# A change to a kernel

A Trainium2 kernel in Tile for eight cores. Each change is traced through the code before it is run; then its result is given, and at the end why.

## The inputs

From the reference program:

~~~python
D_MODEL = 2048
BATCH = 1
SEQ = 128
DEPTH = 1
DEC_BATCH = 1
DEC_SEQ = 128
PAST_LEN = 128
GRID_W = 64
NA_HEADS = 8
HEAD_DIM = 128
NA_WIDTH = NA_HEADS * HEAD_DIM
FOURIER_GROUPS = 4
FOURIER_GROUP_DIM = 256
FOURIER_WIDTH = FOURIER_GROUPS * FOURIER_GROUP_DIM
WIN_ROWS_MAX = 8
WIN_COLS = 16
N_GROUPS = 4
EXPERTS_PER_GROUP = 4
N_EXPERTS = N_GROUPS * EXPERTS_PER_GROUP
TOP_K_FINE = 2
EXPERT_HIDDEN = 512
N_MOD = 6
IN_WIDTH = FOURIER_WIDTH + 3 * NA_WIDTH + 2 * D_MODEL
Q_BLOCK = 128
EPS = 1e-6
NEG_INF = -1e30
kernel_name = "hybrid_fnet_natten_hmoe_diffusion_step"
_drawn_inputs = setup_float32
def setup_float32(seed: int = 0) -> dict:
    key = jax.random.key(0)
    ks = jax.random.split(key, 24)
    f32 = jnp.float32
    def nrm(k, shape, scale):
        return jax.random.normal(k, shape, f32) * scale
    cache_shape = (DEC_BATCH, DEPTH, PAST_LEN, NA_HEADS, HEAD_DIM)
    return {
        "x_prompt": nrm(ks[0], (BATCH, SEQ, D_MODEL), 1.0),
        "x_sample": nrm(ks[1], (DEC_BATCH, DEC_SEQ, D_MODEL), 1.0),
        "cache_k_ctx": nrm(ks[2], cache_shape, 1.0),
        "cache_v_ctx": nrm(ks[3], cache_shape, 1.0),
        "c": nrm(ks[4], (DEC_BATCH, D_MODEL), 1.0),
        "c_ctx": nrm(ks[5], (D_MODEL,), 1.0),
        "norm1_g": 1.0 + nrm(ks[6], (DEPTH, D_MODEL), 0.02),
        "norm2_g": 1.0 + nrm(ks[7], (DEPTH, D_MODEL), 0.02),
        "w_ada": nrm(ks[8], (DEPTH, D_MODEL, N_MOD * D_MODEL), 0.5 * D_MODEL ** -0.5),
        "b_ada": nrm(ks[9], (DEPTH, N_MOD * D_MODEL), 0.01),
        "w_in": nrm(ks[10], (DEPTH, D_MODEL, IN_WIDTH), D_MODEL ** -0.5),
        "b_in": nrm(ks[11], (DEPTH, IN_WIDTH), 0.01),
        "w_fourier": nrm(ks[12], (DEPTH, FOURIER_WIDTH, D_MODEL), FOURIER_WIDTH ** -0.5),
        "w_na_o": nrm(ks[13], (DEPTH, NA_WIDTH, D_MODEL), NA_WIDTH ** -0.5),
        "rpb": nrm(ks[14], (DEPTH, NA_HEADS, 2 * WIN_ROWS_MAX - 1, 2 * WIN_COLS - 1), 0.02),
        "w_out": nrm(ks[15], (DEPTH, D_MODEL, D_MODEL), D_MODEL ** -0.5),
        "w_router_group": nrm(ks[16], (DEPTH, D_MODEL, N_GROUPS), D_MODEL ** -0.5),
        "b_router_group": nrm(ks[17], (DEPTH, N_GROUPS), 0.01),
        "w_router_expert": nrm(ks[18], (DEPTH, D_MODEL, N_EXPERTS), D_MODEL ** -0.5),
        "b_router_expert": nrm(ks[19], (DEPTH, N_EXPERTS), 0.01),
        "w_exp_gate": nrm(ks[20], (DEPTH, N_EXPERTS, D_MODEL, EXPERT_HIDDEN), D_MODEL ** -0.5),
        "w_exp_up": nrm(ks[21], (DEPTH, N_EXPERTS, D_MODEL, EXPERT_HIDDEN), D_MODEL ** -0.5),
        "w_exp_down": nrm(ks[22], (DEPTH, N_EXPERTS, EXPERT_HIDDEN, D_MODEL), EXPERT_HIDDEN ** -0.5),
        "final_norm_g": 1.0 + nrm(ks[23], (D_MODEL,), 0.02),
    }
def setup_float32(seed=0):
    import zlib
    import numpy as np
    out = dict(_drawn_inputs(seed))
    spreads = {}
    factors = {'cache_k_ctx': 2.994,
     'norm1_g': 2.919,
     'norm2_g': 6.919,
     'b_ada': 4.295,
     'b_in': 6.191,
     'rpb': 8.0,
     'b_router_group': 8.0,
     'b_router_expert': 8.0,
     'final_norm_g': 2.877}
    for name, (base, spread) in spreads.items():
        noise = np.random.default_rng([zlib.crc32(name.encode()), seed]).standard_normal(out[name].shape)
        drawn = base * np.exp(spread * noise) if base else spread * noise
        out[name] = __import__('jax').numpy.asarray(drawn.astype(out[name].dtype))
    for name, factor in factors.items():
        out[name] = (out[name] * factor).astype(out[name].dtype)
    return out
def setup_inputs():
    return {k: jnp.asarray(v).astype(jnp.bfloat16) for k, v in setup_float32(0).items()}
~~~

## The kernel

This version passes the check below.

~~~python
import numpy as np
import ml_dtypes
import concourse.bass as bass
from concourse.libnrt import TRN2_NUM_CORES_PER_NODE, PhysicalAddress, logical_to_physical_core_id
from concourse.replica_groups import get_dma_mask_from_physical
from concourse import mybir
BF = mybir.dt.bfloat16
F32 = mybir.dt.float32
F16 = mybir.dt.float16
I32 = mybir.dt.int32
AF = mybir.ActivationFunctionType
OP = mybir.AluOpType
AX = mybir.AxisListType
RG = [list(range(8))]
ALL = ("core_a", "core_b", "hbm")
D = 2048
CAP = 64
EPS = 1e-6
DEPTH = 4
def input_shard_spec():
    return {
        "cache_k_ctx": (None, None, None, ALL, None),
        "cache_v_ctx": (None, None, None, ALL, None),
        "w_fourier": (None, None, ALL),
        "w_na_o": (None, None, ALL),
        "rpb": (None, ALL, None, None),
        "w_out": (None, None, ALL),
        "w_router_group": (None, ALL, None),
        "w_router_expert": (None, ALL, None),
        "w_exp_gate": (None, ALL, None, None),
        "w_exp_up": (None, ALL, None, None),
        "w_exp_down": (None, ALL, None, None),
        "final_norm_g": (ALL,),
    }
def _consts():
    n = np.arange(128)
    ang = 2 * np.pi * np.outer(n, n) / 128.0
    cn, sn = np.cos(ang) / np.sqrt(128.0), np.sin(ang) / np.sqrt(128.0)
    k2 = np.arange(256)
    ang2 = 2 * np.pi * np.outer(k2, k2) / 256.0
    cd, sd = np.cos(ang2) / 16.0, np.sin(ang2) / 16.0
    ident = np.eye(128)
    tri = (n[:, None] < n[None, :]).astype(np.float64)
    ones = np.ones((128, 128))
    iota = np.broadcast_to(np.arange(CAP)[None, :] - 256, (128, CAP))
    flip = np.zeros((128, 128))
    flip[n, 127 - n] = 1.0
    eb = np.zeros((128, 2, 64))
    for b in range(2):
        eb[:, b, b] = eb[:, b, 32 + b] = 1.0
    eb = eb.reshape(128, 128)
    i4 = np.broadcast_to(np.arange(4)[None, :], (128, 4))
    pick = np.zeros((128, 40))
    for b in range(2):
        for i in range(20):
            pick[32 * b + i, 20 * b + i] = 1.0
    dft = [cn, -sn]
    for r in range(8):
        lo = (r % 2) * 128
        for h in range(2):
            dft += [m[h * 128:(h + 1) * 128, lo:lo + 128] for m in (cd, sd)]
    return (
        np.concatenate([ident, tri, ones, flip, iota, eb, i4, pick], axis=1).astype(ml_dtypes.bfloat16),
        np.concatenate(dft, axis=1).astype(np.float16),
    )
def kernel(tc, ins, outs):
    nc = tc.nc
    V, S, G, T = nc.vector, nc.scalar, nc.gpsimd, nc.tensor
    cb_np, cd_np = _consts()
    consts = nc.inline_tensor(cb_np, name="kconsts")
    dftc = nc.inline_tensor(cd_np, name="kdft")
    with (
        tc.sbuf_pool(name="sb", bufs=1) as sb,
        tc.sbuf_pool(name="wp", bufs=1) as wp,
        tc.psum_pool(name="pacc", bufs=5) as pacc,
        tc.psum_pool(name="ptr", bufs=2) as ptr,
        tc.psum_pool(name="pjk", bufs=1) as pjk,
        tc.manual_schedule(),
    ):
        def acc(shape, dt=F32):
            return pacc.tile(shape, dt, name="acc", tag="acc")
        def trp(shape, dt=BF):
            return ptr.tile(shape, dt, name="tr", tag="tr")
        def st(shape, dt, name):
            return sb.tile(shape, dt, name=name)
        def big(name, tag, dt=BF, n=4096):
            return sb.tile([128, n], dt, name=name, tag=tag, bufs=1)
        def t2(name):
            return sb.tile([128, 2, 256], F32, name=name, tag="t2", bufs=7)
        junk_ps = pjk.tile([128, 512], F32, name="junk_ps")
        def warm_pe(n, mov):
            for _ in range(n):
                T.matmul(out=junk_ps[:], lhsT=ident, rhs=mov, start=True, stop=True)
        wd_hist = []
        def wload(out, in_, cut=2):
            n = out.shape[1]
            for lo, hi in ((0, n * (cut - 1) // cut), (n * (cut - 1) // cut, n)):
                d = nc.sync.dma_start(out=out[:, lo:hi], in_=in_[:, lo:hi])
                if len(wd_hist) >= DEPTH:
                    tc.add_manual_dep(
                        d.ins, wd_hist[-DEPTH].ins.name,
                        mybir.DependencyInfo(mybir.DependencyClass.Sync, mybir.DependencyReason.DATA),
                        reason="throttle",
                    )
                wd_hist.append(d)
        def w8():
            return wp.tile([128, 4096], BF, name="w8", tag="w8", bufs=12)
        def bcast(c, k, dst, src):
            return c.remote_dma_broadcast_einops(dst, src, remote_sem=c.sems[k], repeat="R p f -> S p R f")
        def p2p(c, arm, peer, sem, out, in_):
            rank = arm.logical % 8
            here, there = (logical_to_physical_core_id(arm.logical - rank + r) for r in (rank, peer))
            mask, to = get_dma_mask_from_physical(here, there), PhysicalAddress.from_phys(there)
            c.remote_dma(out, in_, remote_sem=sem, pid=to.pnc, routing_id=to.rid, dma_engine_mask=mask)
            return bin(mask).count("1")
        def to_rank0(c, arm, sem, slot, mine):
            rank = arm.logical % 8
            p2p(c, arm, 0, sem, slot(rank), mine)
            phys = [logical_to_physical_core_id(arm.logical - rank + r) for r in range(8)]
            return sum(bin(get_dma_mask_from_physical(p, phys[0])).count("1") for p in phys) if rank == 0 else 0
        mod1 = st([128, 8, 2, 2, 2], F32, "mod1")
        sAll = st([128, 8, 596], BF, "sAll")
        fAll = sAll[:, :, 0:256].bitcast(F16)
        naAll = sb.tile([128, 8, 256], F16, name="naAll", tag="na", bufs=1)
        mAll = big("mAll", "eM", F16).rearrange("p (r f) -> p r f", r=8)
        mod3 = st([128, 8, 5], F32, "mod3")
        mod5 = st([128, 8, 2, 2], F32, "mod5")
        pairIn = st([128, 5, 256], F16, "pairIn")
        C1 = tc.collective(replica_groups=RG, shared_outs=[mod1[:], naAll[:], mAll, sAll[:], mod3[:], mod5[:], pairIn[:]], sems=10)
        cc = C1.__enter__()
        cst = st([128, 684 + CAP], BF, "cst")
        c_in = st([128, 2, 16], BF, "c_in")
        x_sb = big("x", "eA").rearrange("p (b n) -> p b n", b=2)
        wload(x_sb[:, 0, :], ins["x_prompt"][0])
        wload(x_sb[:, 1, :], ins["x_sample"][0])
        S.dma_start(out=c_in[:, 0, :], in_=ins["c_ctx"].rearrange("(p j) -> p j", j=16))
        S.dma_start(out=c_in[:, 1, :], in_=ins["c"][0].rearrange("(p j) -> p j", j=16))
        S.dma_start(out=cst[:], in_=consts[:, :])
        ident, tri, ones, flip = (cst[:, i * 128:(i + 1) * 128] for i in range(4))
        iota = cst[:, 512:512 + CAP]
        ebm = cst[:, 512 + CAP:640 + CAP].rearrange("p (b m) -> p b m", b=2)
        i4c = cst[:, 640 + CAP:644 + CAP]
        pick = cst[0:64, 644 + CAP:684 + CAP]
        b_in, b_ada = ins["b_in"], ins["b_ada"]
        rows = st([96, 2, 128], BF, "rows")
        mhalf = st([128, 2], F32, "mhalf")
        warm = st([128, 2], F32, "warm")
        V.memset(mhalf[:], -0.5)
        epst = st([128, 1], F32, "epst")
        V.memset(epst[:], EPS)
        V.memset(warm[:], 1.0)
        pad = st([128, 2, 2, 8], F32, "pad")
        mx = st([128, 2, 2, 8], F32, "mx")
        mi = st([128, 2, 2, 8], mybir.dt.uint32, "mi")
        V.memset(pad[:], -3.0e38)
        G.dma_start(out=rows[0:96, 0, :], in_=b_ada[0].rearrange("(r c) -> r c", c=128))
        G.tensor_tensor(out=warm[:], in0=warm[:], in1=mhalf[:], op=OP.pow)
        pid = nc.partition_id()
        par, two = pid % 2, pid // 2
        wada = {}
        def load_ada(s):
            t = w8().rearrange("p (j n) -> p j n", j=16)
            src = ins["w_ada"][0, :, 2048 * s:2048 * (s + 1)][:, bass.ds(pid * 256, 256)].rearrange("(p j) n -> p j n", p=128)
            for h in range(2):
                wload(t[:, h * 8:(h + 1) * 8], src[:, h * 8:(h + 1) * 8])
            wada[s] = t
        load_ada(1)
        load_ada(0)
        cdf = st([128, 768], F16, "cdf")
        Cn, nSn, CSr = cdf[:, 0:128], cdf[:, 128:256], cdf[:, 256:768]
        bvrow = st([1, 256], BF, "bvrow")
        brr = st([128, 20], BF, "brr")
        gfb = st([128, 256], BF, "gfb")
        wr = st([128, 2, 20], BF, "wr")
        kc_n = st([128, 128], BF, "kc_n")
        vc = st([128, 128], BF, "vc")
        rpbw = st([128, 128], BF, "rpbw")
        G.dma_start(out=rows[64:80, 1, :], in_=ins["norm1_g"][0].rearrange("(h c) -> h c", h=16))
        G.dma_start(out=rows[0:64, 1, :], in_=b_in[0].rearrange("(r c) -> r c", c=128))
        G.dma_start(out=rows[80:96, 1, :], in_=ins["norm2_g"][0].rearrange("(h c) -> h c", h=16))
        G.dma_start(out=cdf[:, 0:256], in_=dftc[:, 0:256])
        G.dma_start(out=cdf[:, 256:768], in_=dftc[:, 256:][:, bass.ds(pid * 512, 512)])
        G.dma_start(out=bvrow[:], in_=b_in[0:1, 3072:4096][:, bass.ds(two * 256, 256)])
        G.dma_start(out=kc_n[:], in_=ins["cache_k_ctx"][0, 0, :, 0, :])
        rt = ins["rpb"]
        rt = rt.tensor if hasattr(rt, "tensor") else rt
        for r in range(2):
            src = bass.AP(rt, (6 + r) * 31 + 15 - 63, [[1, 64], [31, 2], [1, 64]])
            nc.sync.dma_start(out=rpbw[r * 64:(r + 1) * 64].rearrange("p (a k) -> p a k", a=2), in_=src)
        nc.sync.dma_start(out=vc[:], in_=ins["cache_v_ctx"][0, 0, :, 0, :])
        w_in = ins["w_in"]
        wi = {}
        pair = None
        for i, nm in ((0, "u"), (2, "k"), (1, "q"), (3, "v")):
            if pair is None:
                pair = w8()
                t, keep = pair[:, 0:2048], pair
            else:
                t, keep = pair[:, 2048:4096], None
            pair = keep
            t = t.rearrange("p (j n) -> p j n", j=8)
            src = w_in[0, bass.ds(par * 1024, 1024), 1024 * i:1024 * (i + 1)][:, bass.ds(two * 256, 256)].rearrange("(j p) n -> p j n", p=128)
            wload(t, src)
            wi[nm] = t
        nc.sync.dma_start(out=wr[:, :, 0:4], in_=ins["w_router_group"][0].rearrange("(h p) n -> p h n", h=2))
        nc.sync.dma_start(out=wr[:, :, 4:20], in_=ins["w_router_expert"][0].rearrange("(h p) n -> p h n", h=2))
        for i, nm in ((0, "ga"), (1, "gb")):
            t = w8().rearrange("p (j n) -> p j n", j=16)
            for h in range(2):
                rows_ = bass.ds(par * 1024, 1024) if h == 0 else bass.ds(1024 - par * 1024, 1024)
                src = w_in[0, rows_, 4096 + 2048 * i:6144 + 2048 * i][:, bass.ds(pid * 256, 256)].rearrange("(j p) n -> p j n", p=128)
                wload(t[:, h * 8:(h + 1) * 8], src)
            wi[nm] = t
        fn = w8()
        wF = fn[:, 0:2048].rearrange("p (j n) -> p j n", j=8)
        wload(wF, ins["w_fourier"][0].rearrange("(j p) n -> p j n", p=128))
        wN = fn[:, 2048:4096].rearrange("p (j n) -> p j n", j=8)
        wload(wN, ins["w_na_o"][0].rearrange("(j p) n -> p j n", p=128))
        nc.sync.dma_start(out=brr[:, 0:4], in_=ins["b_router_group"][0:1, :].broadcast_to([128, 4]))
        nc.sync.dma_start(out=brr[:, 4:20], in_=ins["b_router_expert"][0:1, :].broadcast_to([128, 16]))
        nc.sync.dma_start(out=gfb[:], in_=ins["final_norm_g"][:].unsqueeze(0).broadcast_to([128, 256]))
        for s in (3, 4, 2):
            load_ada(s)
        wO = w8().rearrange("p (j n) -> p j n", j=16)
        src = ins["w_out"][0].rearrange("(j p) n -> p j n", p=128)
        for h in range(2):
            wload(wO[:, h * 8:(h + 1) * 8], src[:, h * 8:(h + 1) * 8])
        load_ada(5)
        wg, wu = {}, {}
        def load_gu(name, dst, e):
            halves = []
            for h in range(2):
                t = w8().rearrange("p (j n) -> p j n", j=8)
                src = ins[name][0, e, 1024 * h:1024 * (h + 1), :].rearrange("(j p) n -> p j n", p=128)
                for i in range(2):
                    wload(t[:, i * 4:(i + 1) * 4], src[:, i * 4:(i + 1) * 4])
                halves.append(t)
            dst[e] = halves
        wdn = {}
        for e in range(2):
            load_gu("w_exp_gate", wg, e)
            load_gu("w_exp_up", wu, e)
            for q in range(4):
                if q % 2 == 0:
                    t = w8().rearrange("p (q k n) -> p q k n", q=2, k=4)
                wload(t[:, q % 2], ins["w_exp_down"][0, e, :, q * 512:(q + 1) * 512].rearrange("(k p) n -> p k n", p=128), cut=4 if (e, q) == (1, 3) else 2)
                wdn[e, q] = t[:, q % 2]
        sh2r = st([128, 16, 128], F16, "sh2r")
        ind = st([128, 2, 128], BF, "ind")
        mh = st([128, 16, 64], F16, "mh")
        cs = st([128, 2, 16], F16, "cs")
        S.activation(cs[:], c_in[:], AF.Silu)
        hT = big("hT", "eC", F16)
        ssq1 = st([128, 2], F32, "ssq1")
        rstd1 = st([128, 2], F32, "rstd1")
        diag1 = st([128, 2, 128], F16, "diag1")
        xnT = big("xnT", "eB", F16).rearrange("p (j t) -> p j t", j=16)
        ident16 = st([128, 128], F16, "ident16")
        ident32 = st([128, 128], F32, "ident32")
        V.tensor_copy(ident16[:], ident)
        V.tensor_copy(ident32[:], ident)
        rT = st([128, 40], F32, "rT")
        rA_ps = trp([128, 96])
        T.transpose(rA_ps[:], rows[:, 0, :], ident[0:96, 0:96])
        rA = st([128, 96], F32, "rA")
        V.tensor_copy(rA[:], rA_ps[:])
        V.tensor_copy(rT[:, 8:20].rearrange("p (s h) -> p s h", s=6), rA[:].rearrange("p (s n) -> p s n", s=6)[:, :, bass.ds(pid * 2, 2)])
        for b in range(2):
            S.activation(hT[:, b * 2048:(b + 1) * 2048], x_sb[:, b, :], AF.Square, accum_out=ssq1[:, b:b + 1])
        for b in range(2):
            V.tensor_scalar(out=rstd1[:, b:b + 1], in0=ssq1[:, b:b + 1], scalar1=1.0 / D, scalar2=EPS, op0=OP.mult, op1=OP.add)
            G.tensor_tensor(out=rstd1[:, b:b + 1], in0=rstd1[:, b:b + 1], in1=mhalf[:, b:b + 1], op=OP.pow)
            V.tensor_scalar(out=diag1[:, b, :], in0=ident16[:], scalar1=rstd1[:, b:b + 1], scalar2=None, op0=OP.mult)
            for j4 in range(4):
                ps = acc([128, 4, 128])
                for jj in range(4):
                    T.matmul(out=ps[:, jj, :], lhsT=x_sb[:, b, (j4 * 4 + jj) * 128:(j4 * 4 + jj + 1) * 128], rhs=diag1[:, b, :], start=True, stop=True)
                o = xnT[:, bass.ds(par * 8 + j4 * 4 if j4 < 2 else j4 * 4 - par * 8, 4), b * 128:(b + 1) * 128]
                if j4 % 2:
                    S.activation(o, ps[:], AF.Copy)
                else:
                    V.tensor_copy(o, ps[:])
        modT = st([128, 6, 2, 2], F32, "modT")
        mod01 = st([128, 2, 2, 2], F32, "mod01")
        def ada(s, out):
            ps = trp([128, 2, 2], F32)
            for h in range(2):
                for j in range(16):
                    T.matmul(out=ps[:, h, :], lhsT=wada[s][:, j, h * 128:(h + 1) * 128], rhs=cs[:, :, j], start=(j == 0), stop=(j == 15))
            V.tensor_tensor(out=out, in0=ps[:], in1=rT[:, 8 + 2 * s:10 + 2 * s].unsqueeze(2).broadcast_to([128, 2, 2]), op=OP.add)
        ada(1, mod01[:, 1])
        ada(0, mod01[:, 0])
        inc = bcast(cc, 0, mod1[:].rearrange("p r s h b -> p r (s h b)"), mod01[:].rearrange("p s h b -> p (s h b)"))
        cc.wait_inc(cc.sems[0], inc, acquire=[mod1[:]])
        G.memset(mh[:], 0.0)
        G.memset(sh2r[:], 0.0)
        G.memset(ind[:], 0.0)
        xc = st([128, 2, 256], BF, "xc")
        V.tensor_copy(xc[:], x_sb[:, :, bass.ds(pid * 256, 256)])
        S.activation(warm[:], mhalf[:], AF.Exp)
        rB_ps = trp([128, 96])
        T.transpose(rB_ps[:], rows[:, 1, :], ident[0:96, 0:96])
        rB = st([128, 96], F32, "rB")
        V.tensor_copy(rB[:], rB_ps[:])
        for h in range(2):
            V.tensor_copy(rT[:, 22 + 8 * h:30 + 8 * h], rB[:, 64:80][:, bass.ds(par * 8 if h == 0 else 8 - par * 8, 8)])
        V.tensor_copy(rT[:, 38:40], rB[:, 0:8][:, bass.ds(two * 2, 2)])
        V.tensor_copy(rT[:, 0:4].unsqueeze(2), rB[:, 0:32].rearrange("p (i r) -> p i r", i=4)[:, :, bass.ds(pid, 1)])
        V.tensor_copy(rT[:, 4:8].rearrange("p (i h) -> p i h", i=2), rB[:, 32:64].rearrange("p (i n) -> p i n", i=2)[:, :, bass.ds(pid * 2, 2)])
        V.tensor_copy(rT[:, 20:22], rB[:, 80:96][:, bass.ds(pid * 2, 2)])
        hb = st([128, 4], F32, "hb")
        V.tensor_scalar(out=hb[:], in0=rT[:, 4:8], scalar1=0.5, scalar2=None, op0=OP.mult)
        modL = st([128, 8, 2, 2, 2], F32, "modL")
        for h in range(2):
            V.tensor_copy(modL[:, 4 * h:4 * h + 4], mod1[:, bass.ds(par * 4 if h == 0 else 4 - par * 4, 4)])
        G1 = st([128, 8, 2, 2], F32, "G1")
        for h in range(2):
            V.scalar_tensor_tensor(
                out=G1[:, :, h, :], in0=modL[:, :, 1, h, :], scalar=1.0,
                in1=rT[:, 22 + h:38:2].unsqueeze(2).broadcast_to([128, 8, 2]), op0=OP.add, op1=OP.mult)
        hT = hT.rearrange("p (j t) -> p j t", j=16)
        for j in range(16):
            r, h = j // 2, j % 2
            for b in range(2):
                o, i = hT[:, j, b * 128:(b + 1) * 128], xnT[:, j, b * 128:(b + 1) * 128]
                g, s_ = G1[:, r, h, b:b + 1], modL[:, r, 0, h, b:b + 1]
                if b == 1 and j % 4 != 0 and j < 8:
                    S.activation(o, i, AF.Identity, bias=s_, scale=g)
                else:
                    V.tensor_scalar(out=o, in0=i, scalar1=g, scalar2=s_, op0=OP.mult, op1=OP.add)
        def proj(nm, col):
            ps = acc([128, 256])
            for j in range(16):
                T.matmul(out=ps[:], lhsT=wi[nm][:, j, col * 128:(col + 1) * 128], rhs=hT[:, j, :], start=(j == 0), stop=(j == 15))
            return ps
        def evac(ps, out, bias, func=AF.Identity, scale=1.0):
            S.activation(out, ps[:], func, bias=bias, scale=scale)
        parts = sb.tile([128, 2048], F16, name="parts", tag="teT", bufs=1)
        partU = parts[:, 0:512].rearrange("p (h t) -> p h t", h=2)
        part = parts[:, 512:2048].rearrange("p (h i t) -> p h i t", h=2, i=3)
        for i, nm in enumerate(("u", "k", "q")):
            ps = acc([128, 2, 256])
            for h in range(2):
                for j in range(8):
                    T.matmul(out=ps[:, h, :], lhsT=wi[nm][:, j, h * 128:(h + 1) * 128], rhs=hT[:, j, :], start=(j == 0), stop=(j == 7))
            S.activation(part[:, :, i - 1, :] if i else partU, ps[:], AF.Copy)
        hrow = st([1, 128], BF, "hrow")
        V.memset(hrow[:], 0.5)
        ps = acc([128, 2, 256])
        for b in range(2):
            for j in range(8):
                T.matmul(out=ps[:, b, :], lhsT=hT[:, j, b * 128:(b + 1) * 128], rhs=wi["v"][:, j, :], start=(j == 0), stop=False)
            T.matmul(out=ps[:, b, :], lhsT=hrow[:], rhs=bvrow[:], start=False, stop=True)
        S.activation(part[:, :, 2, :].rearrange("p h (b d) -> p b h d", b=2), ps[:].rearrange("p b (h d) -> p b h d", h=2), AF.Copy)
        for arm in tc.SwitchCoreId([mybir.EngineType.Pool], n=TRN2_NUM_CORES_PER_NODE):
            other = 1 - arm.logical % 2
            incs = [
                p2p(cc, arm, arm.logical % 8 ^ 1, cc.sems[7 + i], pairIn[:, lo:hi], src)
                for i, (lo, hi, src) in enumerate(((0, 2, partU), (2, 4, part[:, other, 0:2]), (4, 5, part[:, other, 2:3])))
            ]
        for i, (lo, hi) in enumerate(((0, 2), (2, 4), (4, 5))):
            cc.wait_inc(cc.sems[7 + i], incs[i], acquire=[pairIn[:, lo:hi]])
        th = sb.tile([128, 2, 2, 256], F32, name="th", tag="ye", bufs=1)
        def gate(gi, h):
            evac(proj(("ga", "gb")[gi], h), th[:, gi, h, :], hb[:, 2 * gi + h:2 * gi + h + 1], AF.Tanh, 0.5)
        gate(0, 0)
        uT = st([128, 2, 256], F16, "uT")
        for h in range(2):
            V.scalar_tensor_tensor(out=uT[:, h, :], in0=partU[:, h], scalar=rT[:, 38 + h:39 + h], in1=pairIn[:, h], op0=OP.add, op1=OP.add)
        kT = st([128, 256], F16, "kT")
        qT = st([128, 256], F16, "qT")
        for i, (t, bi) in enumerate(((kT, 2), (qT, 1))):
            V.scalar_tensor_tensor(out=t[:].unsqueeze(1), in0=part[:, bass.ds(par, 1), i, :], scalar=rT[:, bi:bi + 1], in1=pairIn[:, 2 + i:3 + i], op0=OP.add, op1=OP.add)
        Xf = sb.tile([128, 2, 256], F16, name="Xf", tag="Pw", bufs=2)
        psX = acc([128, 2, 256])
        for b in range(2):
            for h in range(2):
                T.matmul(out=psX[:, b, :], lhsT=uT[:, h, b * 128:(b + 1) * 128], rhs=CSr[:, h * 256:(h + 1) * 256], start=(h == 0), stop=(h == 1))
        V.tensor_copy(Xf[:], psX[:])
        gate(0, 1)
        fT = st([128, 256], F16, "fT")
        psF = acc([128, 256])
        for b in range(2):
            o = psF[:, b * 128:(b + 1) * 128]
            T.matmul(out=o, lhsT=Xf[:, b, 0:128], rhs=Cn, start=True, stop=False)
            T.matmul(out=o, lhsT=Xf[:, b, 128:256], rhs=nSn, start=False, stop=True)
        V.tensor_copy(fT[:], psF[:])
        inc = bcast(cc, 1, fAll, fT[:])
        kcT = st([128, 128], BF, "kcT")
        ps = trp([128, 128])
        T.transpose(ps[:], kc_n[:], ident)
        V.tensor_copy(kcT[:], ps[:])
        biasm = st([128, 256], F32, "biasm")
        V.memset(biasm[:, 128:256], 0.0)
        fl_ps = trp([128, 128], F32)
        T.matmul(out=fl_ps[:], lhsT=flip, rhs=rpbw[:], start=True, stop=True)
        V.tensor_copy(biasm[:, 0:128], fl_ps[:])
        for r in range(2):
            lo = biasm[r * 64:(r + 1) * 64, 0:128].rearrange("p (a k) -> p a k", a=2)[:, :, 0:48]
            G.affine_select(out=lo, in_=lo, pattern=[[0, 2], [1, 48]], compare_op=OP.is_ge, fill=-1e30, base=8, channel_multiplier=-1)
            hi = biasm[r * 64:(r + 1) * 64, 0:128].rearrange("p (a k) -> p a k", a=2)[:, :, 16:64]
            G.affine_select(out=hi, in_=hi, pattern=[[0, 2], [-1, 48]], compare_op=OP.is_ge, fill=-1e30, base=7 - 16, channel_multiplier=1)
        cc.wait_inc(cc.sems[1], inc, acquire=[fAll])
        SC = 128 ** -0.5
        naT = st([128, 256], F16, "naT")
        v16 = st([128, 2, 128], F16, "v16")
        kv = st([128, 2, 128], BF, "kv")
        s_ps, nm_, p16 = [], [], []
        for b in range(2):
            ps = acc([128, 128 * (1 + b)])
            qb = qT[:, b * 128:(b + 1) * 128]
            T.matmul(out=ps[:, 0:128], lhsT=qb, rhs=kT[:, b * 128:(b + 1) * 128], start=True, stop=True)
            if b:
                T.matmul(out=ps[:, 128:256], lhsT=qb, rhs=kcT[:], start=True, stop=True)
            s_ps.append(ps)
        for b in range(2):
            nk = 128 * (1 + b)
            s_sb = st([128, nk], F32, f"s_sb{b}")
            if b:
                V.scalar_tensor_tensor(out=s_sb[:], in0=s_ps[b][:], scalar=SC, in1=biasm[:], op0=OP.mult, op1=OP.add)
            else:
                V.tensor_scalar(out=s_sb[:], in0=s_ps[b][:], scalar1=SC, scalar2=None, op0=OP.mult)
            nm = st([128, 3], F32, f"nm{b}")
            V.tensor_reduce(out=nm[:, 0:1], in_=s_sb[:], axis=AX.X, op=OP.max, negate=True)
            p = st([128, nk], F16, f"p16{b}")
            S.activation(p[:], s_sb[:], AF.Exp, bias=nm[:, 0:1], scale=1.0, accum_out=nm[:, 1:2])
            nm_.append(nm)
            p16.append(p)
        own = part[:, bass.ds(par, 1), 2, :].rearrange("p o (b d) -> p (o b) d", b=2)
        got = pairIn[:, 4].rearrange("p (b d) -> p b d", b=2)
        V.tensor_tensor(out=v16[:], in0=own, in1=got, op=OP.add)
        gate(1, 0)
        diagp = st([128, 2, 128], F16, "diagp")
        for b in range(2):
            V.reciprocal(nm_[b][:, 2:3], nm_[b][:, 1:2])
            V.tensor_scalar(out=diagp[:, b, :], in0=ident16[:], scalar1=nm_[b][:, 2:3], scalar2=None, op0=OP.mult)
        pT = []
        for b in range(2):
            ps = trp([128, 1 + b, 128], F32)
            for i in range(1 + b):
                T.matmul(out=ps[:, i, :], lhsT=p16[b][:, i * 128:(i + 1) * 128], rhs=diagp[:, b, :], start=True, stop=True)
            t = st([128, 1 + b, 128], F16, f"pT{b}")
            V.tensor_copy(t[:], ps[:])
            pT.append(t)
        for b in range(2):
            ps = trp([128, 128], F32)
            T.matmul(out=ps[:], lhsT=v16[:, b, :], rhs=pT[b][:, 0, :], start=True, stop=(b == 0))
            if b:
                T.matmul(out=ps[:], lhsT=vc[:], rhs=pT[b][:, 1, :], start=False, stop=True)
            V.tensor_copy(naT[:, b * 128:(b + 1) * 128], ps[:])
        inc = bcast(cc, 2, naAll[:], naT[:])
        cc.wait_inc(cc.sems[2], inc, acquire=[naAll[:]])
        ps = trp([128, 128], F16)
        T.transpose(ps[:], kT[:, 0:128], ident16[:])
        S.activation(kv[:, 0, :], ps[:], AF.Copy)
        V.tensor_tensor(out=kv[:, 1:2, :], in0=own[:, 0:1], in1=got[:, 0:1], op=OP.add)
        gate(1, 1)
        wr32 = st([128, 2, 20], F32, "wr32")
        V.tensor_copy(wr32[:], wr[:])
        psA = acc([128, 2, 256])
        for hc in range(2):
            for k in range(8):
                T.matmul(out=psA[:, hc, :], lhsT=wF[:, k, hc * 128:(hc + 1) * 128], rhs=fAll[:, k, :], start=(k == 0), stop=(k == 7))
        m1 = t2("m1")
        V.scalar_tensor_tensor(out=m1[:], in0=th[:, 0], scalar=1.0, in1=psA[:], op0=OP.add, op1=OP.mult)
        xcT = st([128, 2, 256], BF, "xcT")
        ps = trp([128, 2, 2, 128])
        for h in range(2):
            for b in range(2):
                T.transpose(ps[:, h, b, :], xc[:, b, h * 128:(h + 1) * 128], ident)
        S.activation(xcT[:], ps[:].rearrange("p h b t -> p h (b t)"), AF.Copy)
        psB = [acc([128, 256]) for _ in range(2)]
        m2 = t2("m2")
        mT = st([128, 2, 256], F16, "mT")
        for h in range(2):
            for k in range(8):
                T.matmul(out=psB[h][:], lhsT=wN[:, k, h * 128:(h + 1) * 128], rhs=naAll[:, k, :], start=(k == 0), stop=(k == 7))
            V.scalar_tensor_tensor(out=m2[:, h, :], in0=th[:, 1, h, :], scalar=1.0, in1=psB[h][:], op0=OP.add, op1=OP.mult)
            V.tensor_tensor(out=mT[:, h, :], in0=m1[:, h, :], in1=m2[:, h, :], op=OP.add)
        inc_m = bcast(cc, 3, mAll, mT[:].rearrange("p h t -> p (h t)"))
        yAll = sb.tile([128, 2, 8, 130], F32, name="yAll", tag="eC", bufs=1)
        kvAll = sb.tile([128, 2, 8, 128], BF, name="kvAll", tag="na", bufs=1)
        G.memset(yAll[:], 0.0)
        G.memset(kvAll[:], 0.0)
        ada(3, modT[:, 3])
        m3 = st([128, 5], F32, "m3")
        V.memset(m3[:], 0.0)
        V.tensor_copy(m3[:, 0:4], modT[:, 3].rearrange("p h b -> p (h b)"))
        ps = trp([64, 1], F32)
        for b in range(2):
            for h in range(2):
                T.matmul(out=ps[32 * b:32 * b + 20, :], lhsT=wr32[:, h, :], rhs=modT[:, 3, h, b:b + 1], start=(h == 0), stop=(h == 1))
        for b in range(2):
            V.tensor_copy(m3[32 * b:32 * b + 20, 4:5], ps[32 * b:32 * b + 20, :])
        inc_3 = bcast(cc, 4, mod3[:], m3[:])
        cc.wait_inc(cc.sems[3], inc_m, acquire=[mAll])
        cc.wait_inc(cc.sems[4], inc_3, acquire=[mod3[:]])
        ada(4, modT[:, 4])
        G2 = st([128, 2, 2], F32, "G2")
        V.scalar_tensor_tensor(out=G2[:], in0=modT[:, 4], scalar=1.0, in1=rT[:, 20:22].unsqueeze(2).broadcast_to([128, 2, 2]), op0=OP.add, op1=OP.mult)
        ada(2, modT[:, 2])
        ga1h = st([128, 2, 2], F32, "ga1h")
        V.tensor_scalar(out=ga1h[:], in0=modT[:, 2], scalar1=0.5, scalar2=None, op0=OP.mult)
        warm_pe(6, mT[:].rearrange("p h t -> p (h t)"))
        x2T, xGT = t2("x2T"), t2("xGT")
        sq = st([128, 2, 256], BF, "sq")
        spay = st([128, 596], BF, "spay")
        for h in range(2):
            psO = acc([128, 256])
            for j in range(16):
                T.matmul(out=psO[:], lhsT=wO[:, j, h * 128:(h + 1) * 128], rhs=mAll[:, j // 2, (j % 2) * 256:(j % 2 + 1) * 256], start=(j == 0), stop=(j == 15))
            for b in range(2):
                sl = slice(b * 128, (b + 1) * 128)
                V.scalar_tensor_tensor(out=x2T[:, h, sl], in0=psO[:, sl], scalar=ga1h[:, h, b:b + 1], in1=xcT[:, h, sl], op0=OP.mult, op1=OP.add)
                V.tensor_scalar(out=xGT[:, h, sl], in0=x2T[:, h, sl], scalar1=G2[:, h, b:b + 1], scalar2=None, op0=OP.mult)
            S.activation(sq[:, h, :], x2T[:, h, :], AF.Square)
        ada(5, modT[:, 5])
        inc_5 = bcast(cc, 6, mod5[:].rearrange("p r h b -> p r (h b)"), modT[:, 5].rearrange("p h b -> p (h b)"))
        xG_ps = acc([128, 2, 256])
        for h in range(2):
            for b in range(2):
                T.transpose(xG_ps[:, b, h * 128:(h + 1) * 128], xGT[:, h, b * 128:(b + 1) * 128], ident32[:])
        S.activation(spay[:, 0:512].rearrange("p (b f) -> p b f", b=2), xG_ps[:], AF.Copy)
        r_ps = trp([128, 2, 32], F32)
        for b in range(2):
            sl = slice(b * 128, (b + 1) * 128)
            for h in range(2):
                T.matmul(out=r_ps[:, b, 0:20], lhsT=xGT[:, h, sl], rhs=wr32[:, h, :], start=(h == 0), stop=(h == 1))
            for h in range(2):
                T.matmul(out=r_ps[:, b, 20:21], lhsT=sq[:, h, sl], rhs=ones[:, 0:1], start=(h == 0), stop=(h == 1))
        V.tensor_copy(spay[:, 512:596].bitcast(F32).rearrange("p (b f) -> p b f", b=2), r_ps[:, :, 0:21])
        inc = bcast(cc, 5, sAll[:].bitcast(F32), spay[:].bitcast(F32))
        inc_s = inc
        x2 = sb.tile([128, 2, 2, 256], BF, name="x2", tag="t2", bufs=7)
        x2_ps = acc([128, 2, 256])
        for h in range(2):
            for b in range(2):
                T.transpose(x2_ps[:, b, h * 128:(h + 1) * 128], x2T[:, h, b * 128:(b + 1) * 128], ident32[:])
        S.activation(x2[:, :, 0, :], x2_ps[:], AF.Copy)
        V.tensor_tensor(out=x2[:, :, 1, :], in0=x2_ps[:], in1=x2[:, :, 0, :], op=OP.subtract)
        V.tensor_copy(mh[:].rearrange("p (r h) m -> p r h m", h=2)[:, :, :, 0:2], mod3[:, :, 0:4].rearrange("p r (h b) -> p r h b", b=2))
        lwp = st([128, 1], F32, "lwp")
        V.tensor_reduce(out=lwp[:], in_=mod3[:, :, 4:5].rearrange("p r o -> p o r"), axis=AX.X, op=OP.add)
        pick32 = st([64, 40], F32, "pick32")
        V.tensor_copy(pick32[:], pick)
        lw_ps = trp([128, 2, 20], F32)
        T.matmul(out=lw_ps[:].rearrange("p b n -> p (b n)"), lhsT=lwp[0:64, :].broadcast_to([64, 128]), rhs=pick32[:], start=True, stop=True)
        Lc = st([128, 2, 20], F32, "Lc")
        V.tensor_tensor(out=Lc[:], in0=lw_ps[:], in1=brr[:].unsqueeze(1).broadcast_to([128, 2, 20]), op=OP.add)
        cc.wait_inc(cc.sems[6], inc_5, acquire=[mod5[:]])
        V.tensor_copy(mh[:, :, 32:34], mod5[:].rearrange("p r h b -> p (r h) b"))
        for q in range(4):
            ps = trp([64, 4, 128], F32)
            for i in range(4):
                T.matmul(out=ps[:, i, :], lhsT=mh[:, 4 * q + i, :], rhs=ident16[:], start=True, stop=True)
            S.activation(sh2r[0:64, 4 * q:4 * q + 4, :], ps[:], AF.Copy)
        cc.wait_inc(cc.sems[5], inc_s, acquire=[sAll[:]])
        sf = sAll[:].bitcast(F32)[:, :, 256:298].rearrange("p r (b f) -> p b f r", b=2)
        rstd2 = st([128, 2, 1], F32, "rstd2")
        V.tensor_reduce(out=rstd2[:], in_=sf[:, :, 20:21, :], axis=AX.X, op=OP.add)
        V.tensor_scalar(out=rstd2[:], in0=rstd2[:], scalar1=1.0 / D, scalar2=EPS, op0=OP.mult, op1=OP.add)
        G.tensor_tensor(out=rstd2[:], in0=rstd2[:], in1=mhalf[:].unsqueeze(2), op=OP.pow)
        raw = st([128, 2, 20], F32, "raw")
        V.tensor_reduce(out=raw[:], in_=sf[:, :, 0:20, :], axis=AX.X, op=OP.add)
        C1.__exit__(None, None, None)
        hs = big("hs", "eB", F16).rearrange("p (r b f) -> p r b f", r=8, b=2)
        for b in range(2):
            S.activation(hs[:, :, b, :], sAll[:, :, b * 256:(b + 1) * 256], AF.Copy, scale=rstd2[:, b, :])
        warm_pe(6, sAll[:, 0, 0:512])
        warm_pe(8, hs[:, 0:2, 0, :])
        rx = big("rx", "eM", n=2048).rearrange("p (e r f) -> p e r f", e=2, r=8)
        C2 = tc.collective(replica_groups=RG, shared_outs=[rx[:, 0], rx[:, 1], yAll[:], kvAll[:]], sems=5)
        c2 = C2.__enter__()
        L = st([128, 2, 20], F32, "L")
        for b in range(2):
            V.scalar_tensor_tensor(out=L[:, b, :], in0=raw[:, b, :], scalar=rstd2[:, b, :], in1=Lc[:, b, :], op0=OP.mult, op1=OP.add)
            V.tensor_copy(pad[:, 0, b, 0:4], L[:, b, 0:4])
        for b in range(2):
            V.max(out=mx[:, 0, b, :], in_=pad[:, 0, b, :])
            V.max_index(out=mi[:, 0, b, :], in_max=mx[:, 0, b, :], in_values=pad[:, 0, b, :])
        ohg = st([128, 2, 4], F32, "ohg")
        i4b = i4c.unsqueeze(1).broadcast_to([128, 2, 4])
        V.tensor_tensor(out=ohg[:], in0=i4b, in1=mi[:, 0, :, 0:1].broadcast_to([128, 2, 4]), op=OP.is_equal)
        fm = st([128, 2, 4, 4], F32, "fm")
        V.tensor_tensor(out=fm[:], in0=L[:, :, 4:20].rearrange("p b (g e) -> p b e g", g=4), in1=ohg[:].unsqueeze(2).broadcast_to([128, 2, 4, 4]), op=OP.mult)
        V.tensor_reduce(out=pad[:, 1, :, 0:4], in_=fm[:], axis=AX.X, op=OP.add)
        for b in range(2):
            V.max(out=mx[:, 1, b, :], in_=pad[:, 1, b, :])
            V.max_index(out=mi[:, 1, b, :], in_max=mx[:, 1, b, :], in_values=pad[:, 1, b, :])
        oh1 = st([128, 2, 4], F32, "oh1")
        V.tensor_tensor(out=oh1[:], in0=i4b, in1=mi[:, 1, :, 0:1].broadcast_to([128, 2, 4]), op=OP.is_equal)
        oh2 = st([128, 2, 4], F32, "oh2")
        V.tensor_tensor(out=oh2[:], in0=i4b, in1=mi[:, 1, :, 1:2].broadcast_to([128, 2, 4]), op=OP.is_equal)
        sel = st([128, 2, 4], F32, "sel")
        V.tensor_tensor(out=sel[:], in0=oh1[:], in1=oh2[:], op=OP.add)
        sel16 = st([128, 2, 4, 4], BF, "sel16")
        V.tensor_tensor(out=sel16[:], in0=sel[:].unsqueeze(2).broadcast_to([128, 2, 4, 4]), in1=ohg[:].unsqueeze(3).broadcast_to([128, 2, 4, 4]), op=OP.mult)
        self_ = sel16[:].rearrange("p b g e -> p b (g e)")
        pos_ps = trp([128, 3, 16], F32)
        T.matmul(out=pos_ps[:, 0, :], lhsT=tri, rhs=self_[:, 0, :], start=True, stop=True)
        T.matmul(out=pos_ps[:, 1, :], lhsT=tri, rhs=self_[:, 1, :], start=True, stop=False)
        T.matmul(out=pos_ps[:, 1, :], lhsT=ones, rhs=self_[:, 0, :], start=False, stop=True)
        T.matmul(out=pos_ps[:, 2, :], lhsT=ones, rhs=self_[:, 0, :], start=True, stop=False)
        T.matmul(out=pos_ps[:, 2, :], lhsT=ones, rhs=self_[:, 1, :], start=False, stop=True)
        posm = st([128, 2, 2], F32, "posm")
        mine = bass.ds(pid * 2, 2)
        V.scalar_tensor_tensor(out=posm[:], in0=self_[:, :, mine], scalar=-256.0, in1=pos_ps[:, 0:2, mine], op0=OP.mult, op1=OP.add)
        P0 = st([128, 2, 2, CAP], BF, "P0")
        def onehot(P):
            V.tensor_tensor(out=P[:], in0=iota.unsqueeze(1).unsqueeze(1).broadcast_to([128, 2, 2, CAP]), in1=posm[:].unsqueeze(3).broadcast_to([128, 2, 2, CAP]), op=OP.is_equal)
        onehot(P0)
        posa = st([128, 2, 16], F32, "posa")
        V.scalar_tensor_tensor(out=posa[:], in0=self_, scalar=-256.0, in1=pos_ps[:, 0:2, :], op0=OP.mult, op1=OP.add)
        lgd = st([128, 2, 5], F32, "lgd")
        V.tensor_tensor(out=lgd[:, :, 0:4], in0=L[:, :, 0:4], in1=mx[:, 0, :, 0:1].broadcast_to([128, 2, 4]), op=OP.subtract)
        V.tensor_tensor(out=lgd[:, :, 4:5], in0=mx[:, 1, :, 1:2], in1=mx[:, 1, :, 0:1], op=OP.subtract)
        eg = st([128, 2, 5], F32, "eg")
        S.activation(eg[:], lgd[:], AF.Exp)
        psel = st([128, 2, 1], F32, "psel")
        V.tensor_reduce(out=psel[:], in_=eg[:, :, 0:4], axis=AX.X, op=OP.add)
        den = st([128, 2, 1], F32, "den")
        ex = st([128, 2, 1], F32, "ex")
        V.scalar_tensor_tensor(out=den[:], in0=eg[:, :, 4:5], scalar=1.0, in1=psel[:], op0=OP.add, op1=OP.mult)
        V.reciprocal(den[:], den[:])
        V.tensor_tensor(out=ex[:], in0=eg[:, :, 4:5], in1=den[:], op=OP.mult)
        c1 = st([128, 2, 4], F32, "c1")
        V.tensor_tensor(out=c1[:], in0=oh1[:], in1=den[:].broadcast_to([128, 2, 4]), op=OP.mult)
        c2_ = st([128, 2, 4], F32, "c2")
        V.tensor_tensor(out=c2_[:], in0=oh2[:], in1=ex[:].broadcast_to([128, 2, 4]), op=OP.mult)
        V.tensor_tensor(out=c1[:], in0=c1[:], in1=c2_[:], op=OP.add)
        cf = st([128, 2, 4, 4], F32, "cf")
        V.tensor_tensor(out=cf[:], in0=c1[:].unsqueeze(2).broadcast_to([128, 2, 4, 4]), in1=ohg[:].unsqueeze(3).broadcast_to([128, 2, 4, 4]), op=OP.mult)
        cmy = st([128, 2, 2], F16, "cmy")
        V.tensor_copy(cmy[:], cf[:].rearrange("p b g e -> p b (g e)")[:, :, mine])
        cnt = st([128, 1], F32, "cnt")
        V.tensor_reduce(out=cnt[:], in_=pos_ps[:, 2, :], axis=AX.X, op=OP.max)
        cnti = st([128, 1], I32, "cnti")
        V.tensor_copy(cnti[:], cnt[:])
        def moe(P, c, ks, base, first):
            ind_ps = trp([64, 128], F32)
            for b in range(2):
                T.matmul(out=ind_ps[:], lhsT=ebm[:, b, :], rhs=P[:, b].rearrange("p e c -> p (e c)"), start=(b == 0), stop=(b == 1))
            for i in range(2):
                S.activation(ind[32 * i:32 * i + 2, i, :], ind_ps[32 * i:32 * i + 2, :], AF.Copy)
            teT = sb.tile([128, 16, 128], BF, name="teT", tag="teT", bufs=1)
            for j4 in range(4):
                ps = acc([128, 4, 128])
                for jj in range(4):
                    j = j4 * 4 + jj
                    for b in range(2):
                        T.matmul(out=ps[:, jj, :], lhsT=hs[:, j // 2, b, (j % 2) * 128:(j % 2 + 1) * 128], rhs=P[:, b].rearrange("p e c -> p (e c)"), start=(b == 0), stop=False)
                    T.matmul(out=ps[:, jj, :], lhsT=sh2r[:, j, :], rhs=ind[:, 0, :], start=False, stop=True)
                if j4 % 2:
                    S.activation(teT[:, j4 * 4:(j4 + 1) * 4, :], ps[:], AF.Copy)
                else:
                    V.tensor_copy(teT[:, j4 * 4:(j4 + 1) * 4, :], ps[:])
            if first:
                S.activation(warm[:], mhalf[:], AF.Silu)
            PwT = sAll[:, :, 0:512].rearrange("p r (e b t) -> p e r b t", e=2, b=2)
            Pws = []
            for b in range(2):
                Pw = sb.tile([128, 8, 2, CAP], BF, name="Pw", tag="Pw", bufs=2)
                V.tensor_tensor(out=Pw[:].rearrange("p r e c -> p (r e) c"), in0=iota.unsqueeze(1).broadcast_to([128, 16, CAP]), in1=posa[:, b].unsqueeze(2).broadcast_to([128, 16, CAP]), op=OP.is_equal)
                Pws.append(Pw)
            hid = sb.tile([128, 2, 4, CAP], BF, name="hid", tag="hid", bufs=1)
            ye = sb.tile([128, 2, 8, 128], BF, name="ye", tag="ye", bufs=1)
            GA = sb.tile([128, 2, 8, 128], F16, name="GA", tag="eA", bufs=1)
            wsl = sb.tile([128, 2], F32, name="wsl", tag="wsl", bufs=1)
            def gates_of_slots(e):
                for i in range(2):
                    ps = acc([128, 512])
                    for h in range(2):
                        T.matmul(out=ps[h * CAP:(h + 1) * CAP, :], lhsT=ind[:, 1, e * CAP:(e + 1) * CAP], rhs=sh2r[:, 8 * i + h:8 * i + 8:2, :], start=True, stop=True)
                    S.activation(GA[:, e, 4 * i:4 * i + 4, :], ps[:], AF.Copy)
            def weights_of_slots():
                ps = trp([128, 2], F32)
                for e in range(2):
                    for h in range(2):
                        for b in range(2):
                            T.matmul(out=ps[h * CAP:(h + 1) * CAP, e:e + 1], lhsT=P[:, b, e, :], rhs=cmy[:, b, e:e + 1], start=(b == 0), stop=(b == 1))
                V.tensor_copy(wsl[:], ps[:])
            def turn(e):
                for b in range(2):
                    ps = trp([128, 8, 128])
                    for r in range(8):
                        for h in range(2):
                            T.transpose(ps[h * CAP:(h + 1) * CAP, r, :], Pws[b][:, r, e, :], ident)
                    S.activation(PwT[:, e, :, b, :], ps[:], AF.Copy)
            def expert_in(e, nm, w):
                ps = acc([128, 4, CAP])
                for j in range(16):
                    for hb_ in range(4):
                        T.matmul(out=ps[:, hb_, :], lhsT=w[e][j // 8][:, j % 8, hb_ * 128:(hb_ + 1) * 128], rhs=teT[:, j, e * CAP:(e + 1) * CAP], start=(j == 0 and hb_ == 0), stop=(j == 15 and hb_ == 3))
                return ps
            def glu(e, pg, pu):
                sg = sb.tile([128, 4, CAP], F32, name="sg", tag="sg", bufs=2)
                S.activation(sg[:], pg[:], AF.Silu)
                V.tensor_tensor(out=hid[:, e], in0=sg[:], in1=pu[:], op=OP.mult)
            def expert_out(e):
                for q in range(4):
                    yps = trp([128, 2, 128], F32)
                    for k in range(4):
                        for h in range(2):
                            T.matmul(out=yps[h * CAP:(h + 1) * CAP], lhsT=hid[:, e, k, :], rhs=wdn[e, q][:, k, :].rearrange("p (d h c) -> p d h c", d=2, h=2)[:, :, h, :], start=(k == 0), stop=(k == 3))
                    V.scalar_tensor_tensor(out=ye[:, e, 2 * q:2 * q + 2, :], in0=yps[:], scalar=wsl[:, e:e + 1], in1=GA[:, e, 2 * q:2 * q + 2, :], op0=OP.mult, op1=OP.mult)
            def send(e):
                inc = c.remote_dma_broadcast_einops(rx[:, e], ye[:, e], remote_sem=c.sems[ks[e]], rearrange="R P S F -> S P R F")
                c.wait_inc(c.sems[ks[e]], inc, acquire=[rx[:, e]])
            psM = []
            def combine(e):
                for b in range(2):
                    for r in range(8):
                        for h in range(2):
                            T.matmul(out=psM[b][h][:], lhsT=PwT[h * CAP:(h + 1) * CAP, e, r, b, :], rhs=rx[h * CAP:(h + 1) * CAP, e, r, :], start=False, stop=(e == 1 and r == 7))
            pg = expert_in(0, "g", wg)
            gates_of_slots(0)
            pu = expert_in(0, "u", wu)
            weights_of_slots()
            glu(0, pg, pu)
            turn(0)
            expert_out(0)
            send(0)
            pg = expert_in(1, "g", wg)
            gates_of_slots(1)
            turn(1)
            pu = expert_in(1, "u", wu)
            glu(1, pg, pu)
            for b in range(2):
                psM.append([acc([128, 128]) for _ in range(2)])
                for h in range(2):
                    for i in range(2):
                        T.matmul(out=psM[b][h][:], lhsT=ident, rhs=base[:, b, i, h * 128:(h + 1) * 128], start=(i == 0), stop=False)
            combine(0)
            if first:
                S.activation(warm[:], epst[:].broadcast_to([128, 2]), AF.Sqrt)
            expert_out(1)
            if not first:
                send(1)
            else:
                for arm in tc.SwitchCoreId([mybir.EngineType.Pool], n=TRN2_NUM_CORES_PER_NODE):
                    send(1)
                    inc = sum(to_rank0(c, arm, c.sems[4], lambda r: kvAll[:, i, r], kv[:, i]) for i in range(2))
                    if inc:
                        c.wait_inc(c.sems[4], inc, acquire=[kvAll[:]])
                for i in range(2):
                    nc.sync.dma_start(out=outs[2 + i][0, 0], in_=kvAll[:, i])
            if first:
                warm_pe(5, teT[:, 0:4, :])
            combine(1)
            return psM
        def finish(c, k0, src, first):
            fm_ = sb.tile([128, 2, 130], F32, name="fmine", tag="fmine", bufs=1)
            jk = sb.tile([128, 128], BF, name="jk", tag="jk", bufs=1)
            for b in range(2):
                for h in range(2):
                    S.activation(jk[:], src[b][1 - h][:], AF.Square, accum_out=fm_[:, b, 129 - h:130 - h])
                    V.tensor_tensor(out=fm_[:, b, h * 64:(h + 1) * 64].bitcast(BF), in0=src[b][h][:], in1=gfb[:, h * 128:(h + 1) * 128], op=OP.mult)
            for arm in tc.SwitchCoreId([mybir.EngineType.Pool], n=TRN2_NUM_CORES_PER_NODE):
                incs = []
                for b in range(2):
                    incs.append((c.sems[k0 + b], to_rank0(c, arm, c.sems[k0 + b], lambda r: yAll[:, b, r], fm_[:, b]), yAll[:, b]))
                for sem, inc, ap in incs:
                    if inc:
                        c.wait_inc(sem, inc, acquire=[ap])
            rstd3 = sb.tile([128, 2], F32, name="rstd3", tag="rstd3", bufs=1)
            fo = big("fo", "eA").rearrange("p (b r f) -> p b r f", b=2, r=8)
            for b in range(2):
                rs = rstd3[:, b:b + 1]
                V.tensor_reduce(out=rs, in_=yAll[:, b, :, 128:130], axis=AX.XY, op=OP.add)
                S.activation(rs, rs, AF.Sqrt, scale=1.0 / D, bias=epst[:])
                V.reciprocal(rs, rs)
                V.tensor_scalar(out=fo[:, b, 0:6], in0=yAll[:, b, 0:6, 0:128].bitcast(BF), scalar1=rs, scalar2=None, op0=OP.mult)
                S.activation(fo[:, b, 6:8], yAll[:, b, 6:8, 0:128].bitcast(BF), AF.Copy, scale=rs)
                nc.sync.dma_start(out=outs[b][0], in_=fo[:, b].rearrange("p r f -> p (r f)"))
        x3p = moe(P0, c2, (0, 1), x2, True)
        finish(c2, 2, x3p, True)
        C2.__exit__(None, None, None)
~~~

## The check

Each version is built for the chip and then run in the instruction-level simulator with its race detector on. The run must end, and the outputs must be finite and agree with the reference within bounds. A version can fail by a data race, a semaphore race, a deadlock, NaN or inf, wrong values, a read of memory that it has not written, or a refusal by the build. The simulator fills memory that was never written with NaN and refuses most reads of bytes that still belong to an earlier tile. Tile gives a tile its slot at its first write; tiles of one tag take their slots in the order in which the code first writes them, while other ready work may be reordered; a deadlock over slots is found when the kernel is built. The race detector takes semaphore waits and drains, with what follows from them, as order. Queue order serves between TensorE's matmuls and transposes, except in the row-tile case below; on another engine it does not order a compute instruction's write after an earlier compute instruction's read, whatever the distance. It also counts as data races, when nothing orders them, two engines on one PSUM bank and 32-partition quadrant, reads included; two matmuls from different row tiles of one tiling mode into one bank and quadrant; and two Pool instructions in which different Q7 cores both read or both write the same 16 partitions, the cores being counted from each operand's start partition. A wait on an engine's compute instruction covers its earlier compute instructions. Most reads of SBUF or PSUM bytes last written under another tensor's name are refused, padding included.

## Change 1, to the kernel above

~~~diff
--- before.py
+++ after.py
@@ -15,6 +15,7 @@
 ALL = ("core_a", "core_b", "hbm")
 D = 2048
 CAP = 64
+STEP = 64
 EPS = 1e-6
 DEPTH = 4
 def input_shard_spec():
@@ -42,7 +43,8 @@
     ident = np.eye(128)
     tri = (n[:, None] < n[None, :]).astype(np.float64)
     ones = np.ones((128, 128))
-    iota = np.broadcast_to(np.arange(CAP)[None, :] - 256, (128, CAP))
+    slot = np.arange(CAP)
+    iota = np.broadcast_to(np.where(slot < STEP, slot - 256, 512)[None, :], (128, CAP))
     flip = np.zeros((128, 128))
     flip[n, 127 - n] = 1.0
     eb = np.zeros((128, 2, 64))
@@ -755,13 +757,19 @@
                 for h in range(2):
                     S.activation(jk[:], src[b][1 - h][:], AF.Square, accum_out=fm_[:, b, 129 - h:130 - h])
                     V.tensor_tensor(out=fm_[:, b, h * 64:(h + 1) * 64].bitcast(BF), in0=src[b][h][:], in1=gfb[:, h * 128:(h + 1) * 128], op=OP.mult)
-            for arm in tc.SwitchCoreId([mybir.EngineType.Pool], n=TRN2_NUM_CORES_PER_NODE):
-                incs = []
+            if first:
+                for arm in tc.SwitchCoreId([mybir.EngineType.Pool], n=TRN2_NUM_CORES_PER_NODE):
+                    incs = []
+                    for b in range(2):
+                        incs.append((c.sems[k0 + b], to_rank0(c, arm, c.sems[k0 + b], lambda r: yAll[:, b, r], fm_[:, b]), yAll[:, b]))
+                    for sem, inc, ap in incs:
+                        if inc:
+                            c.wait_inc(sem, inc, acquire=[ap])
+            else:
                 for b in range(2):
-                    incs.append((c.sems[k0 + b], to_rank0(c, arm, c.sems[k0 + b], lambda r: yAll[:, b, r], fm_[:, b]), yAll[:, b]))
-                for sem, inc, ap in incs:
-                    if inc:
-                        c.wait_inc(sem, inc, acquire=[ap])
+                    inc = bcast(c, k0 + b, yAll[:, b], fm_[:, b])
+                    c.wait_inc(c.sems[k0 + b], inc, acquire=[yAll[:, b]])
+            x3 = keep(src) if first else None
             rstd3 = sb.tile([128, 2], F32, name="rstd3", tag="rstd3", bufs=1)
             fo = big("fo", "eA").rearrange("p (b r f) -> p b r f", b=2, r=8)
             for b in range(2):
@@ -772,6 +780,27 @@
                 V.tensor_scalar(out=fo[:, b, 0:6], in0=yAll[:, b, 0:6, 0:128].bitcast(BF), scalar1=rs, scalar2=None, op0=OP.mult)
                 S.activation(fo[:, b, 6:8], yAll[:, b, 6:8, 0:128].bitcast(BF), AF.Copy, scale=rs)
                 nc.sync.dma_start(out=outs[b][0], in_=fo[:, b].rearrange("p r f -> p (r f)"))
+            return x3
+        def keep(p):
+            t = t2("x3")
+            for b in range(2):
+                for h in range(2):
+                    S.activation(t[:, b, h * 128:(h + 1) * 128], p[b][h][:], AF.Copy)
+            return t
         x3p = moe(P0, c2, (0, 1), x2, True)
-        finish(c2, 2, x3p, True)
+        x3 = finish(c2, 2, x3p, True)
+        x3p.clear()
         C2.__exit__(None, None, None)
+        most = nc.values_load(cnti[0:1, 0:1], min_val=0, max_val=256)
+        with tc.If(most > STEP):
+            for i in range(3):
+                xh = sb.tile([128, 2, 2, 256], BF, name="xh", tag="t2", bufs=7)
+                V.tensor_copy(xh[:, :, 0, :], x3[:])
+                V.tensor_tensor(out=xh[:, :, 1, :], in0=x3[:], in1=xh[:, :, 0, :], op=OP.subtract)
+                for pos in (posm, posa):
+                    V.tensor_scalar(out=pos[:], in0=pos[:], scalar1=-float(STEP), scalar2=None, op0=OP.add)
+                onehot(P0)
+                with tc.collective(replica_groups=RG, shared_outs=[rx[:, 0], rx[:, 1]], sems=2) as c3:
+                    x3 = keep(moe(P0, c3, (0, 1), xh, False))
+            with tc.collective(replica_groups=RG, shared_outs=[yAll[:, 0], yAll[:, 1]], sems=2) as c4:
+                finish(c4, 0, [[x3[:, b, h * 128:(h + 1) * 128] for h in range(2)] for b in range(2)], False)
~~~

### Trace

1. The diff, hunk by hunk.
   - `STEP = 64` is added beside `CAP = 64`.
   - `iota` in the constants becomes `np.where(slot < STEP, slot - 256, 512)`, with the same 64 columns.
   - `finish` puts the old `SwitchCoreId` send under `if first:`. Otherwise it broadcasts each half of `fm_` into `yAll[:, b]` on semaphores `k0 + b`.
   - `finish` calls `x3 = keep(src)` when first, and returns it.
   - `keep` allocates a `t2("x3")` tile and fills it by four ScalarE copies.
   - The tail clears `x3p`, closes C2, loads `cnti` into a register and opens `tc.If(most > STEP)`. The body has three further `moe` passes with `xh` tiles (tag `t2`), `posm`/`posa` shifts, `onehot(P0)`, a two-semaphore collective each, then a last `finish` in a fourth collective.

2. The constants. With 64 columns every `slot` is in 0..63, so `slot < 64` always holds and the value 512 is never selected. `iota` is -256..-193, as before, and is exact in bf16. The slice offsets 512, 512+CAP, 640+CAP do not move.

3. Does the first pass of `finish` lose a wait? The `if first:` arm holds the same `to_rank0` calls on semaphores 2 and 3 and the same `c.wait_inc(sem, inc, acquire=[ap])`. Each semaphore still has one set of senders and one wait, and C2 still has `sems=5`. Nothing was dropped with the indentation.

4. The new access that always runs: `keep(src)`.
   - The copies read `p[b][h][:]`, four [128,128] F32 PSUM tiles, and write `t[:, b, h*128:(h+1)*128]`: columns 0..127 and 128..255 for b=0, the same for b=1. All 512 F32 columns are written.
   - Who writes the source? `combine(1)` ends each accumulation with `stop=(e == 1 and r == 7)`, and Tile orders the reads after it.
   - Can ScalarE collide with VectorE in a bank? The `finish` loop above has VectorE read `src[b][h]` while ScalarE reads `src[b][1 - h]`; the copies come later on ScalarE and touch the same banks. The Trainium skill on PSUM counts any pair of engines on one bank and quadrant, reads included. Tile's bank tracker serialises such a pair within a tensor, and two live tiles do not share a bank. The question closes.
   - ScalarE from PSUM to F32 SBUF is legal.

5. Name lookup. `keep` was earlier a variable in `t, keep = pair[:, 0:2048], pair`. The new `def keep(p)` rebinds it in `kernel`. `finish` is defined earlier but called after the `def`, so it finds the function. The weight loop that used the old name is finished. `x3` in `finish` is local; the outer `x3` takes the return value.

6. The `t2` slots, seven of 2 KiB. First writes in code order: m1, m2, x2T, xGT, x2 use five; `x3` is the sixth; the first `xh` ([128,2,2,256] bf16, 2048 bytes) the seventh. The next `x3`, eighth, takes m1's slot; m1's last reader was the `mT` addition. Next `xh` takes m2's, the next `x3` and `xh` between them take x2T's and xGT's, and the last `x3` x2's. x2 was last read by the first `moe` as `base`. No tile needs a slot whose owner is read later. The tag's count and size do not grow, and no new SBUF tag appears, so the space sum is unchanged.

7. PSUM slots. Pool `acc` has five. At the end of `moe` four belong to `psM`. In the first repeat the earliest `acc` inside `moe` is the `teT` one; the old four have had their last readers in `finish` and `keep`, both earlier, and `x3p.clear()` drops the handles. Within the repeat, `pg` and `pu` are read by `glu` before the four `psM` tiles are first written, just as in pass one. At the second and third trip, `keep(moe(...))` reads the four before the next `moe` begins. No cycle appears.

8. Other reused tags. `GA` and `fo` alternate in `eA`: `fo` of the first finish is read by the output DMA, then `GA` in the repeat waits on its release. `ye`, `hid`, `Pw`, `teT`, `wsl` each have all readers inside their own pass. Are the weights still resident? `w8` has 12 slots, and the last 12 tiles allocated are eight gate/up halves and four down tiles, with none after. `sh2r`, `hs`, `ind`, `P0` are live, single-tag or last of their tag.

9. The register and the branch.
   - `cnti` is I32 written by `V.tensor_copy(cnti[:], cnt[:])` from the maximum over `pos_ps[:, 2, :]`, which sums both `self_` halves through `ones`. It is written before `values_load` and identical in every partition and on every core, since each core computes routing from the broadcast payload. All cores therefore agree on the branch, so its collectives cannot be entered by only some.
   - Is it taken? The average load is 256·2/16 = 32 slots. The kernel before the change holds only 64 slots and agrees with the reference, so no expert is likely to exceed 64. The body is then most likely skipped, yet it is still built.

10. The body, were it taken. A selected token carries pos-256. First trip subtracts 64: tokens 64..127 hit -256..-193; the third covers 192..255. Unselected tokens have pos ≥ 0, after three trips ≥ -192, above -193, so none matches falsely. `xh` splits `x3` into high and low bf16, which `base[:, b, i, ...]` reads as matmul operands with `ident`. `send(0)` and `send(1)` use semaphores 0 and 1 of `sems=2`, both within range.

11. Final `finish` in the branch. `src` is SBUF slices of the last `x3`, legal for both engines. `bcast(c, 0 + b, yAll[:, b], fm_[:, b])` has source [128,130] and destination [128,8,130], fitting `"R p f -> S p R f"`; each wait names its own semaphore. `yAll` is listed in that collective's `shared_outs`.

12. Weighing. The accesses that surely run are the four ScalarE copies and the load of `cnti`; the riskiest is the `keep` read of the `psM` banks, closed by Tile's bank tracking and the completed accumulation of `combine(1)`. The remaining doubt is whether the builder takes collectives inside `tc.If`, which the printed lines do not settle against it. No fault follows from the code; the forecast is a pass.

Verdict before the run: it passes the check (chance of passing: 77 in 100).

### Result

The version passed the check.

## Why change 1 passed

A near version deadlocked:

~~~text
concourse.bass_interp.DeadlockException: Deadlock detected!
Tile acc_3151 (needed by I-3152, InstMatmult from kernel.py::675) is waiting for a slot of tag 'acc' (without tag= or offset=, a tile's tag is its name) of pool 'pacc' (bufs=5); all of that tag's slots are held by acc_2021, acc_2022, acc_2027, acc_2028, acc_3086.
If the tiles on a line above must be live at the same time, raise bufs= for their tag or give some of them another tag.
Core 0, ins I-3153, InstMatmult from kernel.py::675 deadlocked waiting for instruction I-3152, InstMatmult from kernel.py::675 to start in instruction I-3153
[cut]
~~~

From that version to this one:

~~~diff
--- before.py
+++ after.py
@@ -770,4 +770,5 @@
                     inc = bcast(c, k0 + b, yAll[:, b], fm_[:, b])
                     c.wait_inc(c.sems[k0 + b], inc, acquire=[yAll[:, b]])
+            x3 = keep(src) if first else None
             rstd3 = sb.tile([128, 2], F32, name="rstd3", tag="rstd3", bufs=1)
             fo = big("fo", "eA").rearrange("p (b r f) -> p b r f", b=2, r=8)
@@ -780,6 +781,14 @@
                 S.activation(fo[:, b, 6:8], yAll[:, b, 6:8, 0:128].bitcast(BF), AF.Copy, scale=rs)
                 nc.sync.dma_start(out=outs[b][0], in_=fo[:, b].rearrange("p r f -> p (r f)"))
+            return x3
+        def keep(p):
+            t = t2("x3")
+            for b in range(2):
+                for h in range(2):
+                    S.activation(t[:, b, h * 128:(h + 1) * 128], p[b][h][:], AF.Copy)
+            return t
         x3p = moe(P0, c2, (0, 1), x2, True)
-        finish(c2, 2, x3p, True)
+        x3 = finish(c2, 2, x3p, True)
+        x3p.clear()
         C2.__exit__(None, None, None)
         most = nc.values_load(cnti[0:1, 0:1], min_val=0, max_val=256)
@@ -787,14 +796,11 @@
             for i in range(3):
                 xh = sb.tile([128, 2, 2, 256], BF, name="xh", tag="t2", bufs=7)
-                for b in range(2):
-                    for h in range(2):
-                        hi, lo = (xh[:, b, k, h * 128:(h + 1) * 128] for k in range(2))
-                        V.tensor_copy(hi, x3p[b][h][:])
-                        V.tensor_tensor(out=lo, in0=x3p[b][h][:], in1=hi, op=OP.subtract)
+                V.tensor_copy(xh[:, :, 0, :], x3[:])
+                V.tensor_tensor(out=xh[:, :, 1, :], in0=x3[:], in1=xh[:, :, 0, :], op=OP.subtract)
                 for pos in (posm, posa):
                     V.tensor_scalar(out=pos[:], in0=pos[:], scalar1=-float(STEP), scalar2=None, op0=OP.add)
                 onehot(P0)
                 with tc.collective(replica_groups=RG, shared_outs=[rx[:, 0], rx[:, 1]], sems=2) as c3:
-                    x3p = moe(P0, c3, (0, 1), xh, False)
+                    x3 = keep(moe(P0, c3, (0, 1), xh, False))
             with tc.collective(replica_groups=RG, shared_outs=[yAll[:, 0], yAll[:, 1]], sems=2) as c4:
-                finish(c4, 0, x3p, False)
+                finish(c4, 0, [[x3[:, b, h * 128:(h + 1) * 128] for h in range(2)] for b in range(2)], False)
~~~

The place most easily broken is tag `acc`, with `bufs=5`. The four `psM` tiles that `moe` returns fill four slots.

In the near version `x3p` kept those tiles beyond `finish`, into `tc.If(most > STEP)`, where `V.tensor_copy(hi, x3p[b][h][:])` and its subtract read them, and the name stayed bound while the next `moe` was traced. The message shows the outcome: `acc_2021`, `acc_2022`, `acc_2027` and `acc_2028` still hold slots, and the gap of four ids before `acc_2027` fits the four `ident` matmuls. `acc_3086` is likely `pg`: 64 matmuls of `expert_in` lead exactly to `acc_3151`, likely the tile of `gates_of_slots`. `pg` is held until the `Silu` of `glu`, which `tc.manual_schedule()` keeps behind ScalarE's copy of that tile. A sixth slot is wanted.

The passing version copies the sums out before the branch with `x3 = keep(src) if first else None`, then runs `x3p.clear()`. Repeats use `x3 = keep(moe(...))`, so only an SBUF tile crosses from pass to pass. The last `finish` reads slices of `x3`.

The rule, that a tile waits while all slots of its tag are held, comes from the message. Whether the reads inside the branch or the live Python handles held the four is not shown; the edit removes both. The overflow body, if the branch is skipped, was not run.

On a chip. No chip run of this version is shown, and a pass in the simulator leaves that open.

The trace in hindsight. Step 7 decided it: four `psM` slots of five, last readers in `finish` and `keep`.

Recounted: step 6's `t2` order gives twelve first writes over seven slots, the last `x3` in x2's slot; step 8's last twelve `w8` tiles are eight halves and four down tiles; step 10's three shifts cover positions 64 to 255. Step 8's word that `GA` and `fo` alternate in `eA` is loose: between the two `fo` tiles come three `GA` tiles, each read only in its own pass, so its conclusion stands.

Step 12 ranked the `keep` bank read as riskiest, while the near run points at slots. The result settles its doubt whether the builder takes collectives inside `tc.If`. Step 9's claim that the branch is skipped rests on inference and stays open.

To carry over. When PSUM results of one pass feed another pass inside a conditional block, count the slots of the tag that the new pass needs while the old tiles are still held. Check that the old tiles are copied out before the block begins.
